# A change to a kernel

A Trainium2 kernel in Tile. Each change is traced through the code before it is run; then its result is given, and at the end why.

## The reference

~~~python
import math
import jax, jax.numpy as jnp
from jax import lax
import numpy as np
D_MODEL = 1024
BATCH = 1
SEQ = 512
DEPTH = 2
EXPAND = 2
BRANCH = EXPAND * D_MODEL
N_HEADS = 16
QK_HALF = 64
V_DIM = 2 * QK_HALF
QK_WIDTH = N_HEADS * 2 * QK_HALF
N_MIXERS = 2
CHUNK = 128
SGU_GROUPS = 16
SGU_GROUP_DIM = BRANCH // SGU_GROUPS
N_BUCKETS = 32
MAX_DISTANCE = 128
Q_BLOCK = 128
EPS = 1e-6
N_ATTN = (DEPTH + 1) // 2
N_SGU = DEPTH // 2
kernel_name = "hybrid_diffattn_chunked_sgu"
def rms_norm(x, g):
    xf = x.astype(jnp.float32)
    y = xf * lax.rsqrt(jnp.mean(xf * xf, axis=-1, keepdims=True) + EPS)
    return (y * g.astype(jnp.float32)).astype(x.dtype)
def t5_bucket(rel):
    n = jnp.maximum(-rel, 0)
    max_exact = N_BUCKETS // 2
    nf = jnp.maximum(n, 1).astype(jnp.float32)
    large = max_exact + (jnp.log(nf / max_exact) / math.log(MAX_DISTANCE / max_exact)
                         * (N_BUCKETS - max_exact)).astype(jnp.int32)
    large = jnp.minimum(large, N_BUCKETS - 1)
    return jnp.where(n < max_exact, n, large)
def diff_attention_branch(h, w_in, lq1, lk1, lq2, lk2, subln_g, rel_bias, lam_init):
    B, S, _ = h.shape
    proj = h @ w_in
    q = proj[..., :QK_WIDTH].reshape(B, S, N_HEADS, 2, QK_HALF)
    k = proj[..., QK_WIDTH:2 * QK_WIDTH].reshape(B, S, N_HEADS, 2, QK_HALF)
    v = proj[..., 2 * QK_WIDTH:2 * QK_WIDTH + BRANCH].reshape(B, S, N_HEADS, V_DIM)
    gate = proj[..., 2 * QK_WIDTH + BRANCH:]
    lam = (jnp.exp(jnp.sum(lq1.astype(jnp.float32) * lk1.astype(jnp.float32)))
           - jnp.exp(jnp.sum(lq2.astype(jnp.float32) * lk2.astype(jnp.float32))) + lam_init)
    q = q.transpose(3, 0, 2, 1, 4)
    k = k.transpose(3, 0, 2, 1, 4)
    v = v.transpose(0, 2, 1, 3)
    k1, k2 = k[0], k[1]
    nb = S // Q_BLOCK
    qb = q.reshape(2, B, N_HEADS, nb, Q_BLOCK, QK_HALF).transpose(3, 0, 1, 2, 4, 5)
    k_pos = jnp.arange(S, dtype=jnp.int32)
    scale = QK_HALF ** -0.5
    table = rel_bias.astype(jnp.float32)
    def block(args):
        i, q_i = args
        q_pos = i * Q_BLOCK + jnp.arange(Q_BLOCK, dtype=jnp.int32)
        rel = k_pos[None, :] - q_pos[:, None]
        bias = table[t5_bucket(rel)].transpose(2, 0, 1)
        causal = rel <= 0
        def probs(qq, kk):
            s = jnp.einsum('bhqd,bhkd->bhqk', qq, kk).astype(jnp.float32) * scale + bias
            s = jnp.where(causal, s, -jnp.inf)
            return jax.nn.softmax(s, axis=-1)
        a = probs(q_i[0], k1) - lam * probs(q_i[1], k2)
        return jnp.einsum('bhqk,bhkd->bhqd', a.astype(v.dtype), v)
    o = lax.map(block, (jnp.arange(nb, dtype=jnp.int32), qb))
    o = o.transpose(1, 0, 3, 2, 4).reshape(B, S, N_HEADS, V_DIM)
    o = rms_norm(o, subln_g) * (1.0 - lam_init)
    o = o.reshape(B, S, BRANCH)
    return o * jax.nn.silu(gate)
def spatial_gating_branch(h, w_in, v_gain, w_s, b_s):
    B, S, _ = h.shape
    proj = h @ w_in
    u = proj[..., :BRANCH]
    v = rms_norm(proj[..., BRANCH:2 * BRANCH], v_gain)
    gate = proj[..., 2 * BRANCH:]
    v = v.reshape(B, S // CHUNK, CHUNK, SGU_GROUPS, SGU_GROUP_DIM)
    causal = jnp.tril(jnp.ones((CHUNK, CHUNK), dtype=bool))
    w = jnp.where(causal[None], w_s, jnp.zeros((), w_s.dtype))
    y = jnp.einsum('gts,bcsgd->bctgd', w, v) + b_s.T[:, :, None]
    y = y.reshape(B, S, BRANCH)
    return u * y * jax.nn.silu(gate)
def setup_inputs(seed: int = 0) -> dict:
    key = jax.random.key(seed)
    ks = jax.random.split(key, 17)
    f32 = jnp.float32
    n = lambda k, shape, s: jax.random.normal(k, shape, f32) * s
    return {
        "x": n(ks[0], (BATCH, SEQ, D_MODEL), 1.0),
        "rel_bias": n(ks[1], (N_BUCKETS, N_HEADS), 0.5),
        "attn_norm": 1.0 + n(ks[2], (N_ATTN, D_MODEL), 0.02),
        "attn_w_in": n(ks[3], (N_ATTN, D_MODEL, 2 * QK_WIDTH + 2 * BRANCH), D_MODEL ** -0.5),
        "attn_lam_q1": n(ks[4], (N_ATTN, QK_HALF), 0.1),
        "attn_lam_k1": n(ks[5], (N_ATTN, QK_HALF), 0.1),
        "attn_lam_q2": n(ks[6], (N_ATTN, QK_HALF), 0.1),
        "attn_lam_k2": n(ks[7], (N_ATTN, QK_HALF), 0.1),
        "attn_subln": 1.0 + n(ks[8], (N_ATTN, V_DIM), 0.02),
        "attn_w_out": n(ks[9], (N_ATTN, BRANCH, D_MODEL), BRANCH ** -0.5),
        "sgu_norm": 1.0 + n(ks[10], (N_SGU, D_MODEL), 0.02),
        "sgu_w_in": n(ks[11], (N_SGU, D_MODEL, 3 * BRANCH), D_MODEL ** -0.5),
        "sgu_v_norm": 1.0 + n(ks[12], (N_SGU, BRANCH), 0.02),
        "sgu_w_s": n(ks[13], (N_SGU, SGU_GROUPS, CHUNK, CHUNK), CHUNK ** -0.5),
        "sgu_b_s": 1.0 + n(ks[14], (N_SGU, SGU_GROUPS, CHUNK), 0.02),
        "sgu_w_out": n(ks[15], (N_SGU, BRANCH, D_MODEL), BRANCH ** -0.5),
        "final_norm": 1.0 + n(ks[16], (D_MODEL,), 0.02),
    }
def reference(x, rel_bias, attn_norm, attn_w_in, attn_lam_q1, attn_lam_k1, attn_lam_q2,
              attn_lam_k2, attn_subln, attn_w_out, sgu_norm, sgu_w_in, sgu_v_norm, sgu_w_s,
              sgu_b_s, sgu_w_out, final_norm):
    for i in range(DEPTH):
        j = i // N_MIXERS
        if i % N_MIXERS == 0:
            lam_init = 0.8 - 0.6 * math.exp(-0.3 * i)
            h = rms_norm(x, attn_norm[j])
            y = diff_attention_branch(h, attn_w_in[j], attn_lam_q1[j], attn_lam_k1[j],
                                      attn_lam_q2[j], attn_lam_k2[j], attn_subln[j],
                                      rel_bias, lam_init)
            x = x + y @ attn_w_out[j]
        else:
            h = rms_norm(x, sgu_norm[j])
            y = spatial_gating_branch(h, sgu_w_in[j], sgu_v_norm[j], sgu_w_s[j], sgu_b_s[j])
            x = x + y @ sgu_w_out[j]
    return rms_norm(x, final_norm)
_drawn_inputs = setup_inputs
def setup_inputs(seed=0):
    import zlib
    import numpy as np
    out = dict(_drawn_inputs(seed))
    spreads = {}
    factors = {'attn_lam_k1': 3.421,
     'attn_lam_q2': 3.625,
     'attn_subln': 5.257,
     'sgu_norm': 3.438,
     'sgu_v_norm': 8.0,
     'sgu_b_s': 6.214,
     'final_norm': 2.856}
    for name, (base, spread) in spreads.items():
        noise = np.random.default_rng([zlib.crc32(name.encode()), seed]).standard_normal(out[name].shape)
        drawn = base * np.exp(spread * noise) if base else spread * noise
        out[name] = __import__('jax').numpy.asarray(drawn.astype(out[name].dtype))
    for name, factor in factors.items():
        out[name] = (out[name] * factor).astype(out[name].dtype)
    return out
~~~

## The kernel

This version passes the check below. Lines that stand in the diff are not repeated here, as marked.

~~~python
import math
from contextlib import ExitStack
import numpy as np
import concourse.bass as bass
import concourse.tile as tile
from concourse import mybir
from concourse.masks import make_identity
F32 = mybir.dt.float32
F32R = mybir.dt.float32r
I32 = mybir.dt.int32
AF = mybir.ActivationFunctionType
ALU = mybir.AluOpType
P = 128
D = 1024
S = 512
BR = 2048
NH = 16
HALF = 64
NB = S // P
KD = D // P
KB = BR // P
NBUCK = 32
MAXD = 128
EPS = 1e-6
LAM_INIT = 0.8 - 0.6 * math.exp(0.0)
NEG = -3.0e38
TLEN = 640
def bucket_onehot():
    n = (S - 1) - np.arange(TLEN)
    nn = np.maximum(n, 0)
    half = NBUCK // 2
    nf = np.maximum(nn, 1).astype(np.float32)
    large = half + (
        np.log(nf / np.float32(half)) / np.float32(math.log(MAXD / half)) * np.float32(NBUCK - half)
    ).astype(np.int32)
    large = np.minimum(large, NBUCK - 1)
    b = np.where(nn < half, nn, large)
    b = np.where(n < 0, NBUCK, b)
    oh = np.zeros((NBUCK + 1, TLEN), np.float32)
    oh[b, np.arange(TLEN)] = 1.0
    return oh
def build(ctx, tc, x, rel_bias, attn_norm, w_in, lq1, lk1, lq2, lk2, subln, w_out,
          sgu_norm, sgu_w_in, sgu_v_norm, sgu_w_s, sgu_b_s, sgu_w_out, final_norm, onehot, out):
    nc = tc.nc
    def pool(name, bufs, **kw):
        return ctx.enter_context(tc.tile_pool(name=name, bufs=bufs, **kw))
    const = pool("const", 1)
# ... lines 48 to 82 stand in the diff
    for i, t in enumerate((lq1, lk1, lq2, lk2)):
        nc.scalar.dma_start(lt[:, i, :], t.broadcast_to([P, HALF]))
    lj = stp.tile([P, HALF], F32, name="lj")
    ls = const.tile([P, 2], F32, name="ls")
    for i in range(2):
        nc.vector.tensor_tensor_reduce(out=lj, in0=lt[:, 2 * i, :], in1=lt[:, 2 * i + 1, :], scale=1.0,
# ... lines 89 to 94 stand in the diff
    oh = stp.tile([NBUCK + 1, TLEN], F32, name="oh")
    nc.scalar.dma_start(oh, onehot)
    tb = dram.tile([NH, TLEN], F32, name="tb")
    tbs = stp.tile([NH, TLEN], F32, name="tbs")
    for c in range(2):
        pt = bank("pt")
        sl = slice(c * (TLEN // 2), (c + 1) * (TLEN // 2))
        nc.tensor.matmul(pt[0:NH, 0:TLEN // 2], lhsT=tabx, rhs=oh[:, sl], start=True, stop=True)
# ... lines 103 to 209 stand in the diff
                pr = ps.rearrange("p (b n) -> p b n", b=NB)
                if which == 0:
                    pr = pr[:, :, ::-1]
# ... lines 213 to 314 stand in the diff
    vrs = const.tile([P, NB], F32, name="vrs")
    nc.vector.tensor_reduce(vs, vss, mybir.AxisListType.X, ALU.add)
# ... lines 317 to 361 stand in the diff
def kernel(**inputs):
    import concourse.bacc as bacc
    from concourse.bass_utils import run_bass_kernel_spmd
    nc = bacc.Bacc("TRN2", target_bir_lowering=False, num_devices=1)
    arrays, args = {}, []
    named = [(n, np.ascontiguousarray(inputs[n])) for n in _INS] + [("onehot", bucket_onehot())]
    for name, a in named:
        arrays[f"in_{name}"] = a
        args.append(nc.dram_tensor(f"in_{name}", a.shape, mybir.dt.from_np(a.dtype), kind="ExternalInput").ap())
    args.append(nc.dram_tensor("out_y", (1, S, D), F32, kind="ExternalOutput").ap())
    with tile.TileContext(nc) as tc, ExitStack() as ctx:
        build(ctx, tc, *args)
    r = run_bass_kernel_spmd(nc, [arrays], core_ids=[0])
    return r.results[0]["out_y"]
~~~

## The check

Each version is built for the chip and then run in the instruction-level simulator with its race detector on. The run must end, and the outputs must be finite and agree with the reference within bounds. A version can fail by a data race, a semaphore race, a deadlock, NaN or inf, wrong values, a read of memory that it has not written, or a refusal by the build. The simulator fills memory that was never written with NaN and refuses most reads of bytes that still belong to an earlier tile. Tile gives a tile its slot at its first write; tiles of one tag take their slots in the order in which the code first writes them, while other ready work may be reordered; a deadlock over slots is found when the kernel is built.

## Change 1, to the kernel above

~~~diff
--- before.py
+++ after.py
@@ -48,35 +48,165 @@
     wraw = pool("wraw", 2)
     wsp = pool("wsp", 2)
     act = pool("act", 1)
-    wk = pool("wk", 2)
     small = pool("small", 3)
     psum = pool("psum", 8, space=bass.MemoryType.PSUM)
     dram = pool("dram", 1, space=bass.MemoryType.DRAM)
-    def bank(name="ps"):
+    def bank(name):
         return psum.tile([P, S], F32, tag="ps", name=name)
+    def in_src(w, n0):
+        return w[0, :, n0:n0 + 2 * P].rearrange("(k p) n -> p k n", p=P), [KD, 2 * P]
+    def out_src(w, m, c):
+        return w[0, c * S:(c + 1) * S, m * S:(m + 1) * S].rearrange("(k p) n -> p k n", p=P), [4, S]
+    chunks = []
+    for c in range(NH // 2):
+        chunks.append(in_src(w_in, 3 * BR + c * 2 * P))
+    for p in range(NH // 2):
+        for base in (2 * BR, 0, BR):
+            chunks.append(in_src(w_in, base + p * 2 * P))
+    for m in range(2):
+        for c in range(4):
+            chunks.append(out_src(w_out, m, c))
+    for c in range(NH // 2):
+        chunks.append(in_src(sgu_w_in, BR + c * 2 * P))
+    for c in range(NH // 2):
+        for base in (2 * BR, 0):
+            chunks.append(in_src(sgu_w_in, base + c * 2 * P))
+    for m in range(2):
+        for c in range(4):
+            chunks.append(out_src(sgu_w_out, m, c))
+    raws, splits = {}, {}
+    PIECES = 4
+    def load(i):
+        if i < len(chunks) and i not in raws:
+            src, shape = chunks[i]
+            raws[i] = wraw.tile([P] + shape, F32, tag="raw", name="raw")
+            nc.sync.dma_start(raws[i], src)
+    def split(i, piece):
+        if i >= len(chunks):
+            return
+        load(i)
+        shape = chunks[i][1]
+        if i not in splits:
+            splits[i] = [wsp.tile([P] + shape, F32R, tag=t, name=t) for t in ("hi", "lo")] + [0]
+        hi, lo, done = splits[i]
+        if piece < done:
+            return
+        splits[i][2] = piece + 1
+        n = shape[0] // PIECES
+        sl = slice(piece * n, (piece + 1) * n)
+        nc.scalar.copy(hi[:, sl], raws[i][:, sl])
+        nc.vector.tensor_tensor(lo[:, sl], raws[i][:, sl], hi[:, sl].bitcast(F32), ALU.subtract)
+    class Chunk:
+        def __init__(self, i, n):
+            for p in range(PIECES):
+                split(i, p)
+            load(i + 1)
+            self.i, self.n, self.t = i, n, 0
+            self.hi, self.lo = splits[i][0], splits[i][1]
+        def tick(self):
+            self.t += 1
+            for p in range(PIECES):
+                if self.t >= self.n * (p + 1) // (PIECES + 1):
+                    split(self.i + 1, p)
     xr = const.tile([P, NB, D], F32, name="xr")
     xv = x[0].rearrange("(b p) d -> p b d", p=P)
     for b in range(NB):
         nc.sync.dma_start(xr[:, b, :], xv[:, b, :])
+    load(0)
+    gb = const.tile([P, 2, D], F32, name="gb")
+    nc.scalar.dma_start(gb[:, 0, :], attn_norm.broadcast_to([P, D]))
     ident = const.tile([P, P], F32, name="ident")
     make_identity(nc, ident)
     flip = const.tile([P, P], F32, name="flip")
     nc.vector.tensor_copy(flip, ident[:, ::-1])
-    NV = KD + KD + KB + 1
-    vecs = const.tile([NV, P], F32, name="vecs")
-    nc.scalar.dma_start(vecs[0:KD], attn_norm.rearrange("o (k p) -> (o k) p", p=P))
-    nc.scalar.dma_start(vecs[KD:2 * KD], sgu_norm.rearrange("o (k p) -> (o k) p", p=P))
-    nc.scalar.dma_start(vecs[2 * KD:2 * KD + KB], sgu_v_norm.rearrange("o (k p) -> (o k) p", p=P))
-    nc.scalar.dma_start(vecs[2 * KD + KB:NV], subln)
-    pv = bank("pv")
-    nc.tensor.transpose(pv[:, 0:NV], vecs, ident[0:NV, 0:NV])
-    cols = const.tile([P, NV], F32, name="cols")
-    nc.vector.tensor_copy(cols, pv[:, 0:NV])
-    g1 = cols[:, 0:KD]
-    g2 = cols[:, KD:2 * KD]
-    gv = cols[:, 2 * KD:2 * KD + KB]
-    gsub = const.tile([P, 1], F32, name="gsub")
-    nc.vector.tensor_scalar(gsub, cols[:, NV - 1:NV], 1.0 - LAM_INIT, None, ALU.mult)
+    def rsqrt(dst, ssum, n, scale):
+        v = small.tile([P, n], F32, name=f"rv{n}")
+        y = small.tile([P, n], F32, name=f"ry{n}")
+        u = small.tile([P, n], F32, name=f"ru{n}")
+        nc.vector.tensor_scalar(v, ssum, scale, EPS, ALU.mult, ALU.add)
+        nc.vector.tensor_scalar(y.bitcast(I32), v.bitcast(I32), -0.5, 1597463007.0, ALU.mult, ALU.add)
+        for it in range(4):
+            nc.vector.scalar_tensor_tensor(u, v, -0.5, y, ALU.mult, ALU.mult)
+            nc.vector.tensor_tensor(u, u, y, ALU.mult)
+            nc.vector.scalar_tensor_tensor(dst if it == 3 else y, u, 1.5, y, ALU.add, ALU.mult)
+    hT = [act.tile([P, KD, S], F32R, name=f"hT{i}") for i in range(2)]
+    yT = act.tile([P, KB, S], F32, name="yT")
+    junk = act.tile([P, S], F32, name="junk")
+    xs = act.tile([P, D], F32, name="xs")
+    sq = [[const.tile([P, 2], F32, name=f"sq{r}_{b}") for b in range(NB)] for r in range(3)]
+    def square(r, b, m):
+        nc.scalar.activation(junk, xr[:, b, m * S:(m + 1) * S], AF.Square, accum_out=sq[r][b][:, m:m + 1])
+    def row_scale(r, b):
+        ss = small.tile([P, 1], F32, name="ss")
+        rs = small.tile([P, 1], F32, name="rs")
+        nc.vector.tensor_tensor(ss, sq[r][b][:, 0:1], sq[r][b][:, 1:2], ALU.add)
+        rsqrt(rs, ss, 1, 1.0 / D)
+        return rs
+    def norm_rows(r, b):
+        rs = row_scale(r, b)
+        nc.vector.scalar_tensor_tensor(xs, xr[:, b, :], rs, gb[:, r, :], ALU.mult, ALU.mult)
+        sl = slice(b * P, (b + 1) * P)
+        for q in range(KD // 4):
+            pt = bank("ptx")
+            for j in range(4):
+                k = 4 * q + j
+                nc.tensor.transpose(pt[:, j * P:(j + 1) * P], xs[:, k * P:(k + 1) * P], ident)
+            pq = pt.rearrange("p (j n) -> p j n", n=P)
+            nc.scalar.copy(hT[0][:, 4 * q:4 * q + 4, sl], pq)
+            nc.vector.tensor_tensor(hT[1][:, 4 * q:4 * q + 4, sl], pq, hT[0][:, 4 * q:4 * q + 4, sl].bitcast(F32),
+                                    ALU.subtract)
+    def proj_t(ps, w, c):
+        cs = slice(c * P, (c + 1) * P)
+        for k in range(KD):
+            nc.tensor.matmul(ps, lhsT=w.hi[:, k, cs], rhs=hT[0][:, k, :], start=(k == 0), stop=False)
+            nc.tensor.matmul(ps, lhsT=w.hi[:, k, cs], rhs=hT[1][:, k, :], start=False, stop=False)
+            nc.tensor.matmul(ps, lhsT=w.lo[:, k, cs], rhs=hT[0][:, k, :], start=False, stop=(k == KD - 1))
+            w.tick()
+            yield
+    def proj_n(ps, w, b):
+        bs = slice(b * P, (b + 1) * P)
+        for k in range(KD):
+            nc.tensor.matmul(ps, lhsT=hT[0][:, k, bs], rhs=w.hi[:, k, :], start=(k == 0), stop=False)
+            nc.tensor.matmul(ps, lhsT=hT[0][:, k, bs], rhs=w.lo[:, k, :], start=False, stop=False)
+            nc.tensor.matmul(ps, lhsT=hT[1][:, k, bs], rhs=w.hi[:, k, :], start=False, stop=(k == KD - 1))
+            if k % 2:
+                w.tick()
+                yield
+    def out_half(i0, m, store, cs=range(4), acc=None, finish=None):
+        for c in cs:
+            w = Chunk(i0 + c, 16)
+            yh, yl = store(c)
+            for i in range(4):
+                k = 4 * c + i
+                nc.scalar.copy(yh[:, i], yT[:, k, :])
+                nc.vector.tensor_tensor(yl[:, i], yT[:, k, :], yh[:, i].bitcast(F32), ALU.subtract)
+            for b in range(NB):
+                bs = slice(b * P, (b + 1) * P)
+                for j in range(4):
+                    k = 4 * c + j
+                    nc.tensor.matmul(acc[b], lhsT=yh[:, j, bs], rhs=w.hi[:, j, :], start=(k == 0), stop=False)
+                    nc.tensor.matmul(acc[b], lhsT=yh[:, j, bs], rhs=w.lo[:, j, :], start=False, stop=False)
+                    nc.tensor.matmul(acc[b], lhsT=yl[:, j, bs], rhs=w.hi[:, j, :], start=False, stop=(k == KB - 1))
+                    w.tick()
+                    yield
+                if c == 3:
+                    finish(b)
+    def run(g):
+        for _ in g:
+            pass
+    def hT_store(c):
+        o = 4 * (c % 2)
+        return hT[0][:, o:o + 4, :], hT[1][:, o:o + 4, :]
+    def residual(r, m, acc):
+        def finish(b):
+            ms = slice(m * S, (m + 1) * S)
+            nc.vector.tensor_tensor(xr[:, b, ms], acc[b], xr[:, b, ms], ALU.add)
+            square(r, b, m)
+        return finish
+    for b in range(NB):
+        for m in range(2):
+            square(0, b, m)
+        norm_rows(0, b)
     setup = tc.tile_pool(name="setup", bufs=1)
     stp = setup.__enter__()
     lt = stp.tile([P, 4, HALF], F32, name="lt")
@@ -89,6 +219,17 @@
                                        scalar=0.0, op0=ALU.mult, op1=ALU.add, accum_out=ls[:, i:i + 1])
     le = const.tile([P, 2], F32, name="le")
     neglam = const.tile([P, 1], F32, name="neglam")
+    NV = KB + 1
+    vecs = stp.tile([NV, P], F32, name="vecs")
+    nc.scalar.dma_start(vecs[0:KB], sgu_v_norm.rearrange("o (k p) -> (o k) p", p=P))
+    nc.scalar.dma_start(vecs[KB:NV], subln)
+    pv = bank("pv")
+    nc.tensor.transpose(pv[:, 0:NV], vecs, ident[0:NV, 0:NV])
+    cols = const.tile([P, NV], F32, name="cols")
+    nc.vector.tensor_copy(cols, pv[:, 0:NV])
+    gv = cols[:, 0:KB]
+    gsub = const.tile([P, 1], F32, name="gsub")
+    nc.vector.tensor_scalar(gsub, cols[:, KB:NV], 1.0 - LAM_INIT, None, ALU.mult)
     tabx = stp.tile([NBUCK + 1, NH], F32, name="tabx")
     nc.vector.memset(tabx[NBUCK:NBUCK + 1], NEG)
     nc.scalar.dma_start(tabx[0:NBUCK], rel_bias)
@@ -103,107 +244,33 @@
         nc.vector.tensor_copy(tbs[:, sl], pt[0:NH, 0:TLEN // 2])
     nc.scalar.dma_start(tb, tbs)
     setup.__exit__(None, None, None)
-    def rsqrt(dst, ssum, n, scale):
-        v = small.tile([P, n], F32, name=f"rv{n}")
-        y = small.tile([P, n], F32, name=f"ry{n}")
-        u = small.tile([P, n], F32, name=f"ru{n}")
-        nc.vector.tensor_scalar(v, ssum, scale, EPS, ALU.mult, ALU.add)
-        nc.vector.tensor_scalar(y.bitcast(I32), v.bitcast(I32), -0.5, 1597463007.0, ALU.mult, ALU.add)
-        for it in range(4):
-            nc.vector.scalar_tensor_tensor(u, v, -0.5, y, ALU.mult, ALU.mult)
-            nc.vector.tensor_tensor(u, u, y, ALU.mult)
-            nc.vector.scalar_tensor_tensor(dst if it == 3 else y, u, 1.5, y, ALU.add, ALU.mult)
-    hT = [act.tile([P, KD, S], F32R, name=f"hT{i}") for i in range(2)]
-    def norm_rows(b, gcol):
-        ss = small.tile([P, 1], F32, name="ss")
-        rs = small.tile([P, 1], F32, name="rs")
-        xs = wk.tile([P, D], F32, name="xs", bufs=1)
-        nc.scalar.activation(xs, xr[:, b, :], AF.Square, accum_out=ss)
-        rsqrt(rs, ss, 1, 1.0 / D)
-        nc.vector.tensor_scalar(xs, xr[:, b, :], rs, None, ALU.mult)
-        for q in range(KD // 4):
-            pt = bank("ptx")
-            for j in range(4):
-                k = 4 * q + j
-                nc.tensor.transpose(pt[:, j * P:(j + 1) * P], xs[:, k * P:(k + 1) * P], ident)
-            for j in range(4):
-                k = 4 * q + j
-                sl = slice(b * P, (b + 1) * P)
-                nc.scalar.activation(hT[0][:, k, sl], pt[:, j * P:(j + 1) * P], AF.Copy, scale=gcol[:, k:k + 1])
-                nc.vector.scalar_tensor_tensor(hT[1][:, k, sl], pt[:, j * P:(j + 1) * P], gcol[:, k:k + 1],
-                                               hT[0][:, k, sl].bitcast(F32), ALU.mult, ALU.subtract)
-    def split_w(src, shape):
-        raw = wraw.tile([P] + shape, F32, tag="raw", name="raw")
-        nc.sync.dma_start(raw, src)
-        hi = wsp.tile([P] + shape, F32R, tag="hi", name="hi")
-        lo = wsp.tile([P] + shape, F32R, tag="lo", name="lo")
-        n = shape[0] // 2
-        for i in range(2):
-            sl = slice(i * n, (i + 1) * n)
-            nc.scalar.copy(hi[:, sl], raw[:, sl])
-            nc.vector.tensor_tensor(lo[:, sl], raw[:, sl], hi[:, sl].bitcast(F32), ALU.subtract)
-        return hi, lo
-    def in_chunk(w, n0):
-        return split_w(w[0, :, n0:n0 + 2 * P].rearrange("(k p) n -> p k n", p=P), [KD, 2 * P])
-    def proj_t(ps, w, c):
-        cs = slice(c * P, (c + 1) * P)
-        for k in range(KD):
-            nc.tensor.matmul(ps, lhsT=w[0][:, k, cs], rhs=hT[0][:, k, :], start=(k == 0), stop=False)
-            nc.tensor.matmul(ps, lhsT=w[0][:, k, cs], rhs=hT[1][:, k, :], start=False, stop=False)
-            nc.tensor.matmul(ps, lhsT=w[1][:, k, cs], rhs=hT[0][:, k, :], start=False, stop=(k == KD - 1))
-    def proj_n(ps, w, b):
-        bs = slice(b * P, (b + 1) * P)
-        for k in range(KD):
-            nc.tensor.matmul(ps, lhsT=hT[0][:, k, bs], rhs=w[0][:, k, :], start=(k == 0), stop=False)
-            nc.tensor.matmul(ps, lhsT=hT[0][:, k, bs], rhs=w[1][:, k, :], start=False, stop=False)
-            nc.tensor.matmul(ps, lhsT=hT[1][:, k, bs], rhs=w[0][:, k, :], start=False, stop=(k == KD - 1))
-    yT = act.tile([P, KB, S], F32, name="yT")
-    def out_proj(w):
-        with ExitStack() as octx:
-            out_proj_in(octx, w)
-    def out_proj_in(ctx, w):
-        yp = ctx.enter_context(tc.tile_pool(name="yp", bufs=2))
-        for m in range(2):
-            ms = slice(m * S, (m + 1) * S)
-            acc = [bank(f"acc{b}") for b in range(NB)]
-            for c in range(KB // 4):
-                wh, wl = split_w(w[0, c * S:(c + 1) * S, ms].rearrange("(k p) n -> p k n", p=P), [4, S])
-                yh = yp.tile([P, 4, S], F32R, name="yh")
-                yl = yp.tile([P, 4, S], F32R, name="yl")
-                for i in range(2):
-                    ks = slice(4 * c + 2 * i, 4 * c + 2 * i + 2)
-                    ii = slice(2 * i, 2 * i + 2)
-                    nc.scalar.copy(yh[:, ii], yT[:, ks, :])
-                    nc.vector.tensor_tensor(yl[:, ii], yT[:, ks, :], yh[:, ii].bitcast(F32), ALU.subtract)
-                for b in range(NB):
-                    bs = slice(b * P, (b + 1) * P)
-                    for j in range(4):
-                        k = 4 * c + j
-                        nc.tensor.matmul(acc[b], lhsT=yh[:, j, bs], rhs=wh[:, j, :], start=(k == 0), stop=False)
-                        nc.tensor.matmul(acc[b], lhsT=yh[:, j, bs], rhs=wl[:, j, :], start=False, stop=False)
-                        nc.tensor.matmul(acc[b], lhsT=yl[:, j, bs], rhs=wh[:, j, :], start=False, stop=(k == KB - 1))
-            for b in range(NB):
-                nc.vector.tensor_tensor(xr[:, b, ms], acc[b], xr[:, b, ms], ALU.add)
-    scope = tc.tile_pool(name="att", bufs=2)
-    att = scope.__enter__()
-    for b in range(NB):
-        norm_rows(b, g1)
     for c in range(NH // 2):
-        w = in_chunk(w_in, 3 * BR + c * 2 * P)
+        w = Chunk(c, 16)
         for j in range(2):
             ps = bank("psg")
-            proj_t(ps, w, j)
+            run(proj_t(ps, w, j))
             nc.scalar.activation(yT[:, 2 * c + j, :], ps, AF.Silu)
     nc.scalar.activation(le, ls, AF.Exp)
     nc.vector.tensor_tensor(neglam, le[:, 1:2], le[:, 0:1], ALU.subtract)
     nc.vector.tensor_scalar(neglam, neglam, -LAM_INIT, None, ALU.add)
+    scope = tc.tile_pool(name="att", bufs=2)
+    att = scope.__enter__()
+    QKV = {}
     def project_pair(p):
+        i0 = NH // 2 + 3 * p
+        w = Chunk(i0, 16)
+        v = att.tile([P, NB, 2 * P], F32, name="v")
+        for bb in range(2):
+            ps = bank("psv")
+            for i in range(2):
+                yield from proj_n(ps[:, i * 2 * P:(i + 1) * 2 * P], w, 2 * bb + i)
+            nc.scalar.copy(v[:, 2 * bb:2 * bb + 2, :], ps.rearrange("p (b n) -> p b n", b=2))
         qk = []
         for which in range(2):
-            w = in_chunk(w_in, which * BR + p * 2 * P)
+            w = Chunk(i0 + 1 + which, 16)
             for j in range(2):
                 ps = bank("psqk")
-                proj_t(ps, w, j)
+                yield from proj_t(ps, w, j)
                 th = att.tile([P, NB, P], F32R, tag="qkh", name="qkh", bufs=6)
                 tl = att.tile([P, NB, P], F32R, tag="qkl", name="qkl", bufs=6)
                 sc = HALF ** -0.5 if which == 0 else 1.0
@@ -213,102 +280,141 @@
                 nc.scalar.activation(th, pr, AF.Copy, scale=sc)
                 nc.vector.scalar_tensor_tensor(tl, pr, sc, th.bitcast(F32), ALU.mult, ALU.subtract)
                 qk.append((th, tl))
-        w = in_chunk(w_in, 2 * BR + p * 2 * P)
-        v = att.tile([P, NB, 2 * P], F32, name="v")
-        for bb in range(2):
-            ps = bank("psv")
-            for i in range(2):
-                proj_n(ps[:, i * 2 * P:(i + 1) * 2 * P], w, 2 * bb + i)
-            nc.scalar.copy(v[:, 2 * bb:2 * bb + 2, :], ps.rearrange("p (b n) -> p b n", b=2))
-        return qk, v
-    def attention(h, q, k, v):
-        j = h % 2
-        bias = att.tile([P, S], F32, name="bias")
-        nc.gpsimd.dma_start(bias, bass.AP(tensor=tb.tensor, offset=tb.offset + h * TLEN, ap=[[1, P], [1, S]]))
-        po = bank("po")
-        ssq = small.tile([P, NB], F32, name="ssq")
-        for i in range(NB):
+        QKV[p] = qk, v
+    class Head:
+        def __init__(self, h):
+            self.h = h
+            qk, self.v = QKV[h // 2]
+            self.q, self.k = qk[h % 2], qk[2 + h % 2]
+        def scores(self, i):
+            q, k = self.q, self.k
+            if i == 0:
+                self.bias = att.tile([P, S], F32, name="bias")
+                nc.gpsimd.dma_start(self.bias, bass.AP(tensor=tb.tensor, offset=tb.offset + self.h * TLEN,
+                                                       ap=[[1, P], [1, S]]))
+                self.po = None
+                self.e, self.at = {}, {}
             n = (i + 1) * P
             nn = max(n, 2 * P)
-            e = []
             nm = small.tile([P, 2], F32, name="nm")
             l = small.tile([P, 2], F32, name="l")
+            ps = [bank("pss") for _ in range(2)]
+            for t, (a, c) in enumerate(((0, 0), (0, 1), (1, 0))):
+                for f in range(2):
+                    fs = slice(f * HALF, (f + 1) * HALF)
+                    nc.tensor.matmul(ps[f][:, 0:nn], lhsT=q[a][fs, i, :],
+                                     rhs=k[c][fs].rearrange("p b n -> p (b n)")[:, 0:nn],
+                                     start=(t == 0), stop=(t == 2))
+            e = [att.tile([P, S], F32, tag=f"e{f}", name=f"e{f}", bufs=3) for f in range(2)]
             for f in range(2):
-                fs = slice(f * HALF, (f + 1) * HALF)
-                ps = bank("pss")
-                for t, (a, c) in enumerate(((0, 0), (0, 1), (1, 0))):
-                    nc.tensor.matmul(ps[:, 0:nn], lhsT=q[a][fs, i, :], rhs=k[c][fs].rearrange("p b n -> p (b n)")[:, 0:nn],
-                                     start=(t == 0), stop=(t == 2))
-                ef = att.tile([P, S], F32, tag=f"e{f}", name=f"e{f}")
-                nc.vector.tensor_tensor_reduce(out=ef[:, 0:n], in0=ps[:, 0:n], in1=bias[:, S - n:S], scale=-1.0,
-                                               scalar=-NEG, op0=ALU.add, op1=ALU.min, accum_out=nm[:, f:f + 1])
-                nc.scalar.activation(ef[:, 0:n], ef[:, 0:n], AF.Exp, scale=-1.0, bias=nm[:, f:f + 1],
+                nc.vector.tensor_tensor_reduce(out=e[f][:, 0:n], in0=ps[f][:, 0:n], in1=self.bias[:, S - n:S],
+                                               scale=-1.0, scalar=-NEG, op0=ALU.add, op1=ALU.min,
+                                               accum_out=nm[:, f:f + 1])
+                nc.scalar.activation(e[f][:, 0:n], e[f][:, 0:n], AF.Exp, scale=-1.0, bias=nm[:, f:f + 1],
                                      accum_out=l[:, f:f + 1])
-                e.append(ef)
             r = small.tile([P, 2], F32, name="r")
             r2 = small.tile([P, 1], F32, name="r2")
             nc.vector.reciprocal(r, l)
             nc.vector.tensor_tensor(r2, r[:, 1:2], neglam, ALU.mult)
             nc.vector.tensor_scalar(e[0][:, 0:n], e[0][:, 0:n], r[:, 0:1], None, ALU.mult)
             nc.vector.scalar_tensor_tensor(e[0][:, 0:n], e[1][:, 0:n], r2, e[0][:, 0:n], ALU.mult, ALU.add)
+            self.e[i] = e[0]
+        def flip(self, i):
+            n = (i + 1) * P
             pa = bank("pa")
             for b in range(i + 1):
-                nc.tensor.transpose(pa[:, b * P:(b + 1) * P], e[0][:, b * P:(b + 1) * P], ident)
-            at = att.tile([P, S], F32, name="at")
-            nc.vector.tensor_copy(at[:, 0:n], pa[:, 0:n])
+                nc.tensor.transpose(pa[:, b * P:(b + 1) * P], self.e[i][:, b * P:(b + 1) * P], ident)
+            self.at[i] = att.tile([P, S], F32, name="at", bufs=3)
+            nc.scalar.copy(self.at[i][:, 0:n], pa[:, 0:n])
+        def values(self, i):
+            if i == 0:
+                self.po = bank("po")
+                self.ssq = small.tile([P, NB], F32, name="ssq")
+                self.on = att.tile([P, NB, P], F32, name="on")
+            j = self.h % 2
+            po = self.po[:, i * P:(i + 1) * P]
             for b in range(i + 1):
-                nc.tensor.matmul(po[:, i * P:(i + 1) * P], lhsT=at[:, b * P:(b + 1) * P],
-                                 rhs=v[:, b, j * P:(j + 1) * P], start=(b == 0), stop=(b == i))
-        on = att.tile([P, NB, P], F32, name="on")
-        for i in range(NB):
-            nc.scalar.activation(on[:, i, :], po[:, i * P:(i + 1) * P], AF.Square, accum_out=ssq[:, i:i + 1])
-        rs = small.tile([P, NB], F32, name="rso")
-        rsqrt(rs, ssq, NB, 1.0 / P)
-        nc.vector.tensor_tensor(on, po.rearrange("p (b n) -> p b n", b=NB),
-                                rs.unsqueeze(2).broadcast_to([P, NB, P]), ALU.mult)
-        pt = bank("pto")
-        for i in range(NB):
-            nc.tensor.transpose(pt[:, i * P:(i + 1) * P], on[:, i, :], flip)
-        nc.vector.scalar_tensor_tensor(yT[:, h, :], pt, gsub, yT[:, h, :], ALU.mult, ALU.mult)
-    prev = None
-    for p in range(NH // 2 + 1):
-        cur = project_pair(p) if p < NH // 2 else None
-        if prev is not None:
-            qk, v = prev
-            for j in range(2):
-                attention(2 * (p - 1) + j, qk[j], qk[2 + j], v)
-        prev = cur
+                nc.tensor.matmul(po, lhsT=self.at[i][:, b * P:(b + 1) * P], rhs=self.v[:, b, j * P:(j + 1) * P],
+                                 start=(b == 0), stop=(b == i))
+            if i == NB - 1:
+                for ii in range(NB):
+                    nc.scalar.activation(self.on[:, ii, :], self.po[:, ii * P:(ii + 1) * P], AF.Square,
+                                         accum_out=self.ssq[:, ii:ii + 1])
+                rs = small.tile([P, NB], F32, name="rso")
+                rsqrt(rs, self.ssq, NB, 1.0 / P)
+                nc.vector.tensor_tensor(self.on, self.po.rearrange("p (b n) -> p b n", b=NB),
+                                        rs.unsqueeze(2).broadcast_to([P, NB, P]), ALU.mult)
+        def close(self):
+            pt = bank("pto")
+            for i in range(NB):
+                nc.tensor.transpose(pt[:, i * P:(i + 1) * P], self.on[:, i, :], flip)
+            nc.vector.scalar_tensor_tensor(yT[:, self.h, :], pt, gsub, yT[:, self.h, :], ALU.mult, ALU.mult)
+    def attention_steps(heads):
+        items = [(hd, i) for hd in heads for i in range(NB)]
+        slots = [[] for _ in range(len(items) + 4)]
+        for t, (hd, i) in enumerate(items):
+            slots[t].append((2, hd.scores, (i,)))
+            slots[t + 1].append((0, hd.flip, (i,)))
+            slots[t + 2].append((1, hd.values, (i,)))
+            if i == NB - 1:
+                slots[t + 4].append((3, hd.close, ()))
+        return [[(f, a) for _, f, a in sorted(sl, key=lambda z: z[0])] for sl in slots]
+    def interleave(slots, filler, units):
+        n = len(slots)
+        done = 0
+        for t, sl in enumerate(slots):
+            for f, a in sl:
+                f(*a)
+            want = units * (t + 1) // n
+            while done < want:
+                if next(filler, StopIteration) is StopIteration:
+                    break
+                done += 1
+        run(filler)
+    run(project_pair(0))
+    for p in range(1, NH // 2):
+        interleave(attention_steps([Head(2 * p - 2), Head(2 * p - 1)]), project_pair(p), 48)
+    i0 = NH // 2 + 3 * (NH // 2)
+    acc = [bank(f"acc{b}") for b in range(NB)]
+    interleave(attention_steps([Head(NH - 2), Head(NH - 1)]), out_half(i0, 0, hT_store, range(3), acc), 48)
     scope.__exit__(None, None, None)
-    out_proj(w_out)
+    run(out_half(i0, 0, hT_store, [3], acc, residual(1, 0, acc)))
+    yps = tc.tile_pool(name="yp", bufs=2)
+    yp = yps.__enter__()
+    def yp_store(c):
+        return [yp.tile([P, 4, S], F32R, tag=t, name=t) for t in ("yh", "yl")]
+    acc = [bank(f"acc{b}") for b in range(NB)]
+    nc.scalar.dma_start(gb[:, 1, :], sgu_norm.broadcast_to([P, D]))
+    run(out_half(i0 + 4, 1, yp_store, range(4), acc, residual(1, 1, acc)))
+    yps.__exit__(None, None, None)
     for b in range(NB):
-        norm_rows(b, g2)
-    scope = tc.tile_pool(name="sgu", bufs=1)
-    sg_pool = scope.__enter__()
-    wst = sg_pool.tile([P, KB, P], F32, name="wst")
-    wsn = sg_pool.tile([P, KB, P], F32, name="wsn")
-    nc.scalar.dma_start(wsn, sgu_w_s[0].rearrange("g t s -> t g s"))
-    nc.gpsimd.affine_select(wsn, wsn, pattern=[[0, KB], [-1, P]], compare_op=ALU.is_ge, fill=0.0, base=0,
-                            channel_multiplier=1)
+        norm_rows(1, b)
+    scope = tc.tile_pool(name="sgu", bufs=2)
+    sp = scope.__enter__()
+    wst = sp.tile([P, KB, P], F32, name="wst", bufs=1)
     for q in range(KB // 4):
+        wsn = sp.tile([P, 4, P], F32, name="wsn")
+        nc.scalar.dma_start(wsn, sgu_w_s[0, 4 * q:4 * q + 4].rearrange("g t s -> t g s"))
+        nc.gpsimd.affine_select(wsn, wsn, pattern=[[0, 4], [-1, P]], compare_op=ALU.is_ge, fill=0.0, base=0,
+                                channel_multiplier=1)
         pt = bank("ptw")
         for j in range(4):
-            nc.tensor.transpose(pt[:, j * P:(j + 1) * P], wsn[:, 4 * q + j, :], ident)
+            nc.tensor.transpose(pt[:, j * P:(j + 1) * P], wsn[:, j, :], ident)
         nc.vector.tensor_copy(wst[:, 4 * q:4 * q + 4, :], pt.rearrange("p (g t) -> p g t", t=P))
-    bs_bc = sg_pool.tile([P, KB * P], F32, name="bs_bc")
+    bs_bc = sp.tile([P, KB * P], F32, name="bs_bc", bufs=1)
     nc.scalar.dma_start(bs_bc, sgu_b_s.rearrange("o g t -> o (g t)").broadcast_to([P, KB * P]))
-    vn = sg_pool.tile([P, NB, BR], F32, name="vn")
+    i0 += 8
+    vn = sp.tile([P, NB, BR], F32, name="vn", bufs=1)
     vss = const.tile([P, NB, BR // (2 * P)], F32, name="vss")
     for c in range(BR // (2 * P)):
-        w = in_chunk(sgu_w_in, BR + c * 2 * P)
+        w = Chunk(i0 + c, 16)
         for bb in range(2):
             ps = bank("psv2")
             for i in range(2):
-                b = 2 * bb + i
-                proj_n(ps[:, i * 2 * P:(i + 1) * 2 * P], w, b)
+                run(proj_n(ps[:, i * 2 * P:(i + 1) * 2 * P], w, 2 * bb + i))
             for i in range(2):
-                b = 2 * bb + i
-                jk = sg_pool.tile([P, 2 * P], F32, name="jk", bufs=2)
-                nc.scalar.activation(jk, ps[:, i * 2 * P:(i + 1) * 2 * P], AF.Square, accum_out=vss[:, b, c:c + 1])
+                nc.scalar.activation(junk[:, 0:2 * P], ps[:, i * 2 * P:(i + 1) * 2 * P], AF.Square,
+                                     accum_out=vss[:, 2 * bb + i, c:c + 1])
             nc.vector.tensor_copy(vn[:, 2 * bb:2 * bb + 2, c * 2 * P:(c + 1) * 2 * P],
                                   ps.rearrange("p (b n) -> p b n", b=2))
     vs = small.tile([P, NB], F32, name="vs")
@@ -317,45 +423,47 @@
     rsqrt(vrs, vs, NB, 1.0 / BR)
     for b in range(NB):
         nc.vector.tensor_scalar(vn[:, b, :], vn[:, b, :], vrs[:, b:b + 1], None, ALU.mult)
+    i0 += 8
     for c in range(KB // 2):
-        wu = in_chunk(sgu_w_in, c * 2 * P)
-        pu = []
+        w = Chunk(i0 + 2 * c, 16)
+        sg = []
         for j in range(2):
-            ps = bank("psu")
-            proj_t(ps, wu, j)
-            pu.append(ps)
-        wg = in_chunk(sgu_w_in, 2 * BR + c * 2 * P)
+            ps = bank("psgt")
+            run(proj_t(ps, w, j))
+            sg.append(sp.tile([P, S], F32, name="sg", bufs=3))
+            nc.scalar.activation(sg[j], ps, AF.Silu)
+        w = Chunk(i0 + 2 * c + 1, 16)
         for j in range(2):
             g = 2 * c + j
-            ps = bank("psgt")
-            proj_t(ps, wg, j)
-            sg = sg_pool.tile([P, S], F32, name="sg", bufs=2)
-            nc.scalar.activation(sg, ps, AF.Silu)
-            ug = sg_pool.tile([P, S], F32, name="ug", bufs=2)
-            nc.vector.tensor_tensor(ug, pu[j], sg, ALU.mult)
             py = bank("psy")
             for b in range(NB):
                 nc.tensor.matmul(py[:, b * P:(b + 1) * P], lhsT=vn[:, b, g * P:(g + 1) * P], rhs=wst[:, g, :],
                                  start=True, stop=True)
-            yb = sg_pool.tile([P, NB, P], F32, name="yb", bufs=2)
+            yb = sp.tile([P, NB, P], F32, name="yb")
             bb = bs_bc[:, g * P:(g + 1) * P].unsqueeze(1).broadcast_to([P, NB, P])
             nc.vector.scalar_tensor_tensor(yb, py.rearrange("p (b t) -> p b t", b=NB), gv[:, g:g + 1], bb,
                                            ALU.mult, ALU.add)
-            nc.vector.tensor_tensor(yT[:, g, :], yb.rearrange("p b t -> p (b t)"), ug, ALU.mult)
+            ybf = yb.rearrange("p b t -> p (b t)")
+            nc.vector.tensor_tensor(ybf, ybf, sg[j], ALU.mult)
+            ps = bank("psu")
+            run(proj_t(ps, w, j))
+            nc.vector.tensor_tensor(yT[:, g, :], ps, ybf, ALU.mult)
+    i0 += 16
     scope.__exit__(None, None, None)
-    out_proj(sgu_w_out)
-    fp = ctx.enter_context(tc.tile_pool(name="fp", bufs=1))
-    fin = fp.tile([P, D], F32, name="fin")
+    yps = tc.tile_pool(name="yp2", bufs=2)
+    yp = yps.__enter__()
+    fin = yp.tile([P, D], F32, name="fin", bufs=1)
     nc.scalar.dma_start(fin, final_norm.rearrange("(o d) -> o d", o=1).broadcast_to([P, D]))
+    acc = [bank(f"acc{b}") for b in range(NB)]
+    run(out_half(i0, 0, hT_store, range(4), acc, residual(2, 0, acc)))
+    acc = [bank(f"acc{b}") for b in range(NB)]
+    run(out_half(i0 + 4, 1, yp_store, range(4), acc, residual(2, 1, acc)))
     ov = out[0].rearrange("(b p) d -> p b d", p=P)
     for b in range(NB):
-        ss = small.tile([P, 1], F32, name="ssf")
-        rs = small.tile([P, 1], F32, name="rsf")
-        xs = wk.tile([P, D], F32, name="xs", bufs=1)
-        nc.scalar.activation(xs, xr[:, b, :], AF.Square, accum_out=ss)
-        rsqrt(rs, ss, 1, 1.0 / D)
+        rs = row_scale(2, b)
         nc.vector.scalar_tensor_tensor(xr[:, b, :], xr[:, b, :], rs, fin, ALU.mult, ALU.mult)
         nc.sync.dma_start(ov[:, b, :], xr[:, b, :])
+    yps.__exit__(None, None, None)
 _INS = ["x", "rel_bias", "attn_norm", "attn_w_in", "attn_lam_q1", "attn_lam_k1", "attn_lam_q2", "attn_lam_k2",
         "attn_subln", "attn_w_out", "sgu_norm", "sgu_w_in", "sgu_v_norm", "sgu_w_s", "sgu_b_s", "sgu_w_out",
         "final_norm"]
~~~

### Trace

**Step 1. The hunks.**
- Hunk 1: pool `wk` goes; a `chunks` list, `load`, `split`, `Chunk` (tags `raw`, `hi`, `lo`, two slots each), `gb`, `junk`, `xs`, `sq`, generator projections, `out_half`, `residual`; `norm_rows(0, b)` moves ahead of the setup pool.
- Hunk 2: `vecs` (17 rows) enters the setup pool; `cols`, `gv` and `gsub` are re-indexed.
- Hunk 3: old helpers go; gate loop uses `Chunk`; `project_pair` becomes a generator, v first.
- Hunk 4: attention becomes `Head` steps interleaved with projection, then with the first out-projection; SGU pool changes (`wsn` in four-group tiles, `junk` for `jk`).
- Hunk 5: SGU gate before u; final projection in `yp2`; output rows use `row_scale(2, b)`.

**Step 2. Do chunk indices match the list?** List sizes are 8 gates, 24 attention (v, q, k per pair), 8 out, 8 SGU v, 16 (gate, u), 8 out, so 72. The gate loop uses 0..7. `i0 = NH // 2 + 3 * p` gives 8 for v, 9 for q, 10 for k, ending at 31. Then `i0` is 32 and 36; `i0 += 8` gives 40..47; again 48, with `i0 + 2 * c` gate and `+ 1` u to 63; `i0 += 16` gives 64 and 68. All agree with the bases. `Chunk(71)` calls `load(72)`, stopped by `i < len(chunks)`.

**Step 3. Are all pieces split before use?** The constructor runs `split(i, p)` for all four pieces; `if piece < done` skips finished ones. Row counts 8 and 4 give pieces of 2 and 1. Ticks per chunk: `proj_t` 8 twice, `proj_n` 4 four times, `out_half` 16; always 16. Thresholds `16 * (p + 1) // 5` are 3, 6, 9, 12. Each piece of the next chunk is written once, in order.

**Step 4. Can two slots of `raw`, `hi`, `lo` cycle?** During chunk i, `hi(i+1)` takes the slot of i-1, whose matmuls all precede `Chunk(i)`. `load(i+1)` sits after the splits of i, so raw i-1 was fully read. At chunk 0, raws 0 and 1 fill both slots; in the middle, raw 20 replaces raw 18. Every waited release is earlier in code order, so no cycle appears.

**Step 5. First norm.** `square(0, b, m)` fills both columns of `sq[0][b]` before `row_scale` adds them. `gb[:, 0, :]` is loaded. `xs` is x·rs·g, so transposes already contain the gain, and the `hT` pair is copy and remainder; `pq` and the slice are both [128, 4, 128]. The subtract has one PSUM and one SBUF input, which VectorE may take. Same value as the old column gain.

**Step 6. `vecs`.** `NV = KB + 1` is 17; rows 0..15 and 16 are DMAed, transposed with `ident[0:NV, 0:NV]`; `cols[:, KB:NV]` is subln. `g1`, `g2` have no remaining user. `vecs` is read only inside `setup`'s lifetime; `cols` is in `const`.

**Step 7. Do six `qkh` slots suffice for four live plus four new?** There are eight items and twelve slots, so `want` is 4(t+1). The filler uses 16 units for v, so q0' and q1' are written after units 24 and 32, taking the two spare slots. k0' follows unit 40, at t = 10; k1' follows unit 48, in `run(filler)`. The old pair's last scores are at t = 7. Both later writes therefore need releases that precede them in code. `v` has two slots: pair p-1's attention ended in the former `interleave`.

**Step 8. Order inside attention.** At t: scores(t), flip(t-1), values(t-2), close(t-4). `e` made at t is read at t+1, three slots; `at` made at t+1 is read at t+2, three slots. Head A: `po` opens at t = 2 and is last read at t = 5 by the `self.on` multiply; B's opens at 6. A closes at 7, while B's `on` is first written at 9, in another slot. `neglam` is written before. `Head` is built after `QKV[p-1]` is complete, as the former call drains its filler.

**Step 9. Banks in the last interleave.** Four `acc` are held, `po` makes five; `pss` twice makes seven; `pa` or `pto` is transient. Eight exist. Any wait is on a reader earlier in code. In `project_pair` only one projection bank is open. Does `start=True` spoil an open group? The PSUM page of the Trainium skill says it clears the has-written bits of a whole bank; groups in `po` and in the two halves of `psv` run one after another, and each `acc[b]` has its own bank, with `start` only at k = 0. The two `pss` tiles take the two 64-row halves in separate banks, which avoids the row-tile collision that page warns of.

**Step 10. `hT` as y storage.** `hT_store` writes while heads 14 and 15 run. Pair 7's projection already ended, and attention reads `qk` and `v`, not `hT`. c = 0..2 reads `yT` heads 0..11, all closed; c = 3 with heads 12..15 runs after the interleave. c = 2 rewrites the rows of c = 0; Tile orders that write after the reads. `finish` comes after k = 15.

**Step 11. Later norms.** `residual(1, 0)` and `(1, 1)` fill `sq[1][b]` before `norm_rows(1, b)`; `residual(2, ...)` does so for the output. `gb[:, 1, :]` is DMAed first. `yp_store` looks up `yp` at call time, hence `yp2` at the end.

**Step 12. SGU.** `pattern=[[0, 4], [-1, P]]` keeps t ≥ s in each four-group tile. `ybf` is (y·gv + b)·silu(gate), then multiplied by u; product order alone changed. `sg` has three slots: the next c's second tile waits on this c's first, already read.

**Step 13. Space, bytes per partition, tiles padded to 32.** `const`: 16384 + 8192 + 1024 + 384 (`sq`) + 384 (small ones) = 26368. `wraw` 16384, `wsp` 32768, `act` 32768 + 32768 + 2048 + 4096 = 71680, `small` 15 tags × 96 = 1440. Base 148640. `att`: 24576 + 8192 + 4096 + 12288 + 6144 + 4096 = 59392, total 208032. `sgu`: 8192 + 4096 + 8192 + 32768 + 6144 + 4096 = 63488, total 212128. The SBUF page of the Trainium skill gives about 208 KiB usable, 212992 bytes; 864 are left. The earlier version's same sum is 210464. It fits, unless fixed constants take more than 864 bytes; the printed lines show no such use.

**Step 14. Weighing.** No value, slot or order fault was found. The riskiest new access is the `hT` overwrite during the last attention, closed by `interleave` draining `project_pair` before `out_half` starts. The thin place is the SGU space total, where a build refusal would come first. The forecast is a pass.

Verdict before the run: it passes the check (chance of passing: 80 in 100).

### Result

The version passed the check.

## Why change 1 passed

A near version gave wrong values:

~~~text
output 0 (1, 512, 1024): relative error 1.183e+00 (under 2e-2 is asked for); farthest at (0, 383, 73): 6.151636600494385 for -12.797887802124023
~~~

From that version to this one:

~~~diff
--- before.py
+++ after.py
@@ -294,5 +294,5 @@
                                                        ap=[[1, P], [1, S]]))
                 self.po = None
-                self.e = {}
+                self.e, self.at = {}, {}
             n = (i + 1) * P
             nn = max(n, 2 * P)
@@ -325,6 +325,6 @@
             for b in range(i + 1):
                 nc.tensor.transpose(pa[:, b * P:(b + 1) * P], self.e[i][:, b * P:(b + 1) * P], ident)
-            self.at = att.tile([P, S], F32, name="at")
-            nc.scalar.copy(self.at[:, 0:n], pa[:, 0:n])
+            self.at[i] = att.tile([P, S], F32, name="at", bufs=3)
+            nc.scalar.copy(self.at[i][:, 0:n], pa[:, 0:n])
         def values(self, i):
             if i == 0:
@@ -335,5 +335,5 @@
             po = self.po[:, i * P:(i + 1) * P]
             for b in range(i + 1):
-                nc.tensor.matmul(po, lhsT=self.at[:, b * P:(b + 1) * P], rhs=self.v[:, b, j * P:(j + 1) * P],
+                nc.tensor.matmul(po, lhsT=self.at[i][:, b * P:(b + 1) * P], rhs=self.v[:, b, j * P:(j + 1) * P],
                                  start=(b == 0), stop=(b == i))
             if i == NB - 1:
~~~

The easiest place to break is the attention pipeline. At slot t the sort by priority runs `flip(t-1)` first, then `values(t-2)`, then `scores(t)`. So the transposed probabilities of block i+1 are made before those of block i are consumed. The line that keeps this right is `self.at[i] = att.tile([P, S], F32, name="at", bufs=3)`, with `values` reading `self.at[i]`. The rule comes from the code: a name rebound before its reader is built makes the reader refer to the new tile.

The near version kept one `self.at` per head. `values(0)`, `values(1)` and `values(2)` then multiplied by the tiles of blocks 1, 2 and 3. `values(3)` stayed right, because the next `flip` belongs to another `Head` or does not exist. Each wrong tile was fully written over the columns read (block i+1 fills (i+2)·128 columns, block i reads (i+1)·128), so the result was finite. Tile ordered the accesses of the tile actually named, so neither a race nor NaN is expected.

The message fits: relative error 1.183, farthest at row 383, the last row of block 2. It does not name the tile, but the differing lines are only these. Three slots cover the two tiles alive at once.

On a chip. No chip run of this version is shown, and a pass in the simulator leaves that open.

The trace in hindsight. The forecast was right. Step 8 is the deciding one: it gives the timing, "`at` made at t+1 is read at t+2, three slots", but counts only slots. It quotes neither the priority order nor the `self.at[i]` key that keeps block i's tile apart from block i+1's.

One step is false. Step 7 says "pair p-1's attention ended in the former `interleave`". The loop runs heads 2p-2 and 2p-1, which are pair p-1, in the same call as `project_pair(p)`; the pair that ended is p-2, and its `v` slot is the one reused.

The space sums in step 13 recount exactly: 148640, 208032, 212128, 864 left, 210464 before. The build's acceptance settles the open doubt about fixed constants. No step rested on left-out lines.

To carry over. When a kernel's stages are software-pipelined by a slot schedule, list the calls of one slot in their sorted order and check that no attribute passed between stages is rebound before its reader is built, unless it is keyed by block, besides counting the pool's slots.
